# A change to a kernel

A Trainium2 kernel in Tile. Each change is traced through the code before it is run; then its result is given, and at the end why.

## The inputs

From the reference program:

~~~python
D_MODEL = 1024
BATCH = 1
SEQ = 256
DEPTH = 2
GRID_W = 64
CTX_LEN = 256
N_MIXERS = 2
N_A_LAYERS = (DEPTH + N_MIXERS - 1) // N_MIXERS
N_B_LAYERS = DEPTH // N_MIXERS
DN_ALPHA = (2.0 * DEPTH) ** 0.25
DN_BETA = (8.0 * DEPTH) ** -0.25
LN_EPS = 1e-5
CHUNK = 128
ROWS_PER_CHUNK = CHUNK // GRID_W
A_WIDTH = D_MODEL
A_HEADS = 8
A_GROUP = A_WIDTH // A_HEADS
GLA_HEADS = 4
GLA_DK = D_MODEL // 2 // GLA_HEADS
GLA_DV = D_MODEL // GLA_HEADS
GLA_QK = GLA_HEADS * GLA_DK
GLA_V = GLA_HEADS * GLA_DV
GLA_GATE_RANK = 16
GLA_TAU = 16.0
GLA_CHUNK = 64
GLA_IN = 2 * GLA_QK + 2 * GLA_V + 2 * GLA_GATE_RANK
PEER_HEADS = 8
PEER_NKEYS = 128
PEER_EXPERTS = PEER_NKEYS * PEER_NKEYS
PEER_QDIM = 128
PEER_HALF = PEER_QDIM // 2
PEER_TOPK = 16
PEER_BLOCK = 128
CHUNK_2 = 64
PE_DIM = 256
EPS = 1e-6
M_HEADS = 4
M_DK = 256
M_DV = 256
M_QK = M_HEADS * M_DK
M_V = M_HEADS * M_DV
CONV_K = 4
R_HEADS = 4
R_DK = 256
R_DV = 512
R_QK = R_HEADS * R_DK
R_V = R_HEADS * R_DV
def setup_inputs(seed=0):
    out = dict(first_inputs(seed))
    for name, value in second_inputs(seed + 1).items():
        if name != "x":
            out[name + "_2"] = value
    return out
def setup_inputs(seed=0):
    import zlib
    import numpy as np
    out = dict(_drawn_inputs(seed))
    spreads = {}
    factors = {'ctx': 3.191,
     'c_ctx': 4.461,
     'b_mod': 3.118,
     'a_norm_g': 8.0,
     'a_norm_b': 8.0,
     'a_b_s': 22.276,
     'b_w_gate': 2.992,
     'b_gate_bias': 8.0,
     'b_gn_g': 36.356,
     'conv_b_2': 8.0,
     'm_norm_g_2': 3.063,
     'r_norm_g_2': 2.778,
     'b_ff2_2': 3.299,
     'norm3_g_2': 14.737}
    for name, (base, spread) in spreads.items():
        noise = np.random.default_rng([zlib.crc32(name.encode()), seed]).standard_normal(out[name].shape)
        drawn = base * np.exp(spread * noise) if base else spread * noise
        out[name] = __import__('jax').numpy.asarray(drawn.astype(out[name].dtype))
    for name, factor in factors.items():
        out[name] = (out[name] * factor).astype(out[name].dtype)
    return out
~~~

## The kernel

This version passes the check below. Parts that the changes do not touch are left out, as marked.

~~~python
from contextlib import ExitStack
import numpy as np
import concourse.bass as bass
import concourse.tile as tile
import concourse.bacc as bacc
from concourse import mybir
from concourse.bass_utils import run_bass_kernel_spmd
F = mybir.dt.float32
R = mybir.dt.float32r
F16 = mybir.dt.float16
U32 = mybir.dt.uint32
U8 = mybir.dt.uint8
AF = mybir.ActivationFunctionType
OP = mybir.AluOpType
# ... lines 15 to 18 left out
RMS_EPS = 1e-6
# ... lines 20 to 23 left out
LOOK = 2
# ... lines 25 to 34 left out
NIL = Nil()
def drain(gen):
    for _ in gen:
        pass
def braid(main, n_main, side, n_side):
    done = 0.0
    for _ in main:
# ... lines 42 to 45 left out
    for _ in side:
        yield
class Body:
    def __init__(self, nc, tc, sb, ps, dram, order):
        self.nc, self.tc, self.sb, self.pp, self.dram = nc, tc, sb, ps, dram
        self.order = order
        self.dry = order is None
        self.asked = []
        self.cur = self.n_dma = self.n_split = self.live = self.ahead = 0
        self.raw, self.ready = {}, {}
        self.uid = 0
        self.mm, self.tr = nc.tensor.matmul, nc.tensor.transpose
        self.tick, self.due = 0, []
    def t(self, shape, dt=F, tag="", bufs=1):
        if self.dry:
            return NIL
        self.uid += 1
        return self.sb.tile(shape, dt, tag=tag, name=f"{tag}_{self.uid}", bufs=bufs)
    def p(self, shape, tag):
        if self.dry:
            return NIL
        self.uid += 1
        return self.pp.tile(shape, F, tag=tag, name=f"{tag}_{self.uid}", bufs={"acc": 4, "u": 2, "s": 2}[tag])
    def r4(self):
        return self.t([128, 1024], F, "r4", 3)
    def r2(self):
        return self.t([128, 512], F, "k2", 2)
    def r1(self):
        return self.t([128, 256], F, "k1", 6)
    def slot(self, shape, dt=F):
        return self.t(shape, dt, "H", 4)
    def act(self, out, in_, f=AF.Copy, **k):
        self.nc.scalar.activation(out, in_, f, **k)
    def row(self, name, off, n=1024, tile_=None):
        r = self.r4() if tile_ is None else tile_
        if not self.dry:
            a = self.dram[name]
            self.nc.sync.dma_start(r[:, :n], bass.AP(tensor=a.tensor, offset=a.offset + off, ap=[[0, 128], [1, n]]))
        return r
    def later(self, fn, n=1):
        if not self.dry:
            self.due.append((self.tick + n, fn))
    def settle(self, all_=True):
        while self.due and (all_ or any(t <= self.tick for t, _ in self.due)):
            now = [d for d in self.due if all_ or d[0] <= self.tick]
# ... lines 91 to 97 stand in the diff
        assert self.order[self.cur] == (name, i, split)
        o = self.order
        while True:
            while self.n_dma < len(o) and self.live < 4:
                nm, j, _ = o[self.n_dma]
                raw = self.t([128, 1024], F, "raw", 4)
                self.nc.sync.dma_start(raw, self.dram[nm][j])
# ... lines 105 to 111 stand in the diff
                else:
                    h, l = self.t([128, 1024], R, "wh", 3), self.t([128, 1024], R, "wl", 3)
                    self.act(h, raw)
                    self.nc.vector.tensor_sub(l, raw, h.bitcast(F))
                    self.ready[self.n_split] = (h, l)
                    self.live -= 1
                    self.ahead += 1
                self.n_split += 1
                continue
            break
        if split:
            self.ahead -= 1
        else:
            self.live -= 1
        self.tick += 1
        self.settle(False)
        got = self.ready.pop(self.cur)
        self.cur += 1
        return got
    def mm_b(self, ps, w, x, n=128, cols=slice(None)):
        (wh, wl), (xh, xl) = w, x
        for k in range(8):
            a, b = wh[:, k * n:(k + 1) * n], wl[:, k * n:(k + 1) * n]
            self.mm(ps, a, xh[:, k, cols], start=k == 0, stop=False)
            self.mm(ps, a, xl[:, k, cols], start=False, stop=False)
            self.mm(ps, b, xh[:, k, cols], start=False, stop=k == 7)
    def mm_a(self, ps, w, xh, xl, start, stop):
        wh, wl = w
        for t in range(2):
            a, b = xh[:, t * 128:(t + 1) * 128], xl[:, t * 128:(t + 1) * 128]
            for d in range(2):
                self.mm(ps[t][d], a, wh[:, d * 512:(d + 1) * 512], start=start, stop=False)
            for d in range(2):
                self.mm(ps[t][d], a, wl[:, d * 512:(d + 1) * 512], start=False, stop=False)
            for d in range(2):
# ... lines 147 to 156 stand in the diff
        drain(self.gemm_a(*a, **k))
        return self.out
    def xt(self, src, dst, scale=None, shift=None, nk=8, off=0, tag="s"):
        v = self.nc.vector
        pend = None
        for j in range(nk // 2):
            ps = self.p([128, 2, 256], tag)
            for k in range(2):
                for t in range(2):
                    self.tr(ps[:, k, t * 128:(t + 1) * 128], src(t, 2 * j + k), self.ident)
            h, l = dst[0][:, 2 * j:2 * j + 2, off:off + 256], dst[1][:, 2 * j:2 * j + 2, off:off + 256]
            if scale is None:
                y = ps
            else:
                y = self.t([128, 2, 256], F, "k2", 2)
                for k in range(2):
                    s = scale(2 * j + k)
                    if shift is None:
                        v.tensor_scalar(y[:, k], ps[:, k], s, None, op0=OP.mult)
                    else:
                        v.tensor_scalar(y[:, k], ps[:, k], s, shift(2 * j + k), op0=OP.mult, op1=OP.add)
            self.act(h, y)
            if pend is not None:
                v.tensor_sub(*pend)
            pend = (l, y, h.bitcast(F))
            yield
        v.tensor_sub(*pend)
    def xt_tiles(self):
        return self.t([128, 8, 256], R, "xth"), self.t([128, 8, 256], R, "xtl")
    def rstd(self, out, var, eps, n=1):
        self.nc.vector.tensor_scalar(out, var, eps, None, op0=OP.add)
        self.nc.gpsimd.tensor_tensor(out, out, self.mhalf if n == 1 else self.mhalf4, op=OP.pow)
    def norm(self, x, n=1024):
        v = self.nc.vector
        nb = max(1, n // 512)
        st, mv = self.t([128, 2, 6], F, "st", 2), self.t([128, 2], F, "mv", 2)
# ... lines 193 to 210 left out
        self.col = self.t([128, self.n_col], F, "col")
# ... lines 212 to 216 left out
        self.xl, self.xc = self.t([128, 2, 1024], F, "xl"), self.t([128, 2, 1024], F, "xc")
        self.ident = self.cst[:, 0:128]
        self.upper = self.cst[:, 128:256]
# ... lines 220 to 231 left out
    def c(self, name, a=0, n=None):
        o, w = COLS[name]
        n = w - a if n is None else n
        return self.col[:, o + a:o + a + n]
    def mods(self, i, j, tag="s"):
        v = self.nc.vector
        ps = self.p([128, 256], tag)
        bias = self.k1()
# ... lines 240 to 246 left out
        row = self.k1()
# ... lines 248 to 252 left out
        tp = self.p([128, 2, 128], tag)
# ... lines 254 to 280 left out
    def mixer0(self):
# ... lines 282 to 285 left out
        xh, xl = self.slot([128, 8, 512], R), self.slot([128, 8, 512], R)
        drain(self.mods(0, 0))
        drain(self.mods(0, 1))
        for s in (0, 1):
            drain(self.xt(lambda t, k: X[s][:, t, k * 128:(k + 1) * 128], (xh, xl),
                          lambda k: self.mT[:, 0, 1, k, s:s + 1], lambda k: self.mT[:, 0, 0, k, s:s + 1], off=256 * s))
        V, U = self.slot([128, 4, 1024]), self.slot([128, 4, 1024])
        def group(name, g, x):
            ps = [self.p([128, 512], "acc") for _ in range(4)]
            for kp in range(4):
                wh, wl = self.W(name, g * 4 + kp)
                for k in range(2):
                    a, b = wh[:, k * 512:(k + 1) * 512], wl[:, k * 512:(k + 1) * 512]
                    for t in range(4):
                        c = slice(t * 128, (t + 1) * 128)
                        first, last = kp + k == 0, kp == 3 and k == 1
# ... lines 302 to 305 left out
        gr, br = self.row("a_g", 0), self.row("a_b", 0)
# ... lines 307 to 313 left out
        for t in range(4):
            mv, r = self.t([128, 2], F, "mv", 2), self.t([128, 1], F, "rs", 2)
# ... lines 316 to 320 left out
        drain(self.mods(0, 2))
# ... lines 322 to 333 left out
        for s in (0, 1):
            drain(self.xt(lambda t, k: U[:, 2 * s + t, k * 128:(k + 1) * 128], (uh, ul), off=256 * s, tag="u"))
        gs = [self.row_of(0, 2, s) for s in range(2)]
        for g in (0, 1):
# ... lines 338 to 345 left out
            if g == 0:
                drain(self.mods(0, 3))
                drain(self.mods(0, 4))
    def hat_xt(self, x, fold, space=None):
        if space is None:
            xt = self.xt_tiles()
        else:
            sp = self.slot([128, 2, 8, 256], R)
            xt = (sp[:, 0], sp[:, 1])
        yield from self.xt(lambda t, k: x[:, t, k * 128:(k + 1) * 128], xt, *fold)
        self.xt_out = xt
    def routing(self, li, x):
        v, nc, dry = self.nc.vector, self.nc, self.dry
        pk = {n: self.t([128, 256], F16, "pk" + n) for n in ("i1", "i2", "wh", "wl")}
        self.pk = pk
        v16 = self.t([128, 2, 8, 2, 16], F, "v16")
        iu = self.t([128, 2, 8, 2, 16], U32, "iu")
        tv = self.t([128, 2, 8, 16], F, "tv")
        tp = self.t([128, 2, 8, 16], U32, "tp")
        keys = self.t([128, 256], F, "keys")
# ... lines 366 to 424 left out
        vw = lambda a, pat, **k: a if dry else a.rearrange(pat, **k)
# ... lines 426 to 441 left out
        gf = self.t([128, 2, 256], F, "r4", 3)
# ... lines 443 to 458 left out
        I = []
# ... lines 460 to 489 left out
            v.tensor_sub(pk["wl"][:, c], ps[:, 2], pk["wh"][:, c])
# ... lines 491 to 493 left out
        for pr in range(n // 2):
# ... lines 495 to 503 left out
    def gate(self, piece, H):
# ... lines 505 to 520 left out
        def mult(t0, ps):
# ... lines 522 to 546 left out
        for i, _ in enumerate(main):
# ... lines 548 to 572 left out
    def peer(self, li, x, sides=None):
# ... lines 574 to 576 left out
        def with_side(gen, n, key):
            if key in sides:
                gen = braid(gen, n, *sides[key])
            drain(gen)
# ... lines 581 to 589 left out
        acc = self.accs()
# ... lines 591 to 596 left out
        g2 = self.gate(2, hs(2))
# ... lines 598 to 616 left out
    def gla_gates(self, x, wsp):
        nc, v = self.nc, self.nc.vector
        gw = self.k1()
# ... lines 620 to 623 left out
        ps = self.p([32, 256], "s")
        self.mm_b(ps, (gh, gl), x, n=32)
# ... lines 626 to 628 left out
        for d in range(2):
# ... lines 630 to 632 left out
            A, M = self.r4v(), self.r4v()
            for hp in range(2):
                ps = self.p([128, 2, 256], "s")
                for k in range(2):
                    h = 2 * hp + k
                    self.mm(ps[:, k], wg[:, h * 128:(h + 1) * 128], gT, start=True, stop=True)
                    bias = self.c("gbT", d * 4 + h, 1)
# ... lines 640 to 658 left out
    def k1(self):
        return self.t([128, 256], F, "k1", 6)
# ... lines 661 to 674 left out
    def gla_ctx(self, x):
        nc, v = self.nc, self.nc.vector
        A = self.slot([128, 5632])
# ... lines 678 to 680 left out
        self.S = self.t([128, 2, 4, 256], F, "xc")
# ... lines 682 to 688 left out
        ps = self.accs()
        gemm = self.gemm_a("bv", 0, x, ps=ps)
        for _ in range(3):
            next(gemm)
            yield
        for d in gates:
# ... lines 695 to 712 left out
            if d == 0:
                drain(gemm)
# ... lines 715 to 732 left out
    def gla_lat(self, x):
        nc, v = self.nc, self.nc.vector
        C = self.slot([128, 5632])
        view = lambda o, n, pat, **k: C[:, o:o + n] if self.dry else C[:, o:o + n].rearrange(pat, **k)
# ... lines 737 to 750 left out
        ps = self.accs()
# ... lines 752 to 802 left out
        drain(gv)
# ... lines 804 to 806 left out
        ps = self.run_a("br", 0, x)
# ... lines 808 to 813 left out
        cm = self.t([128, 2, 2, 128], U8, "k1", 6)
# ... lines 815 to 838 left out
        ps = self.accs()
        for h in range(4):
            a0, a1 = att(h, 0), att(h, 1)
            Q0, Q1 = K[0][1], K[1][1]
            for t in range(2):
# ... lines 844 to 852 left out
                for n, (l, j) in enumerate(todo):
                    self.mm(o, l, vh[j], start=False, stop=n == 2)
        for t in range(2):
            y = self.r4()
            self.head_norm([ps[t][h // 2][:, (h % 2) * 256:(h % 2 + 1) * 256] for h in range(4)], y, LN_EPS)
            v.tensor_mul(rr[:, t], rr[:, t], y)
        xt = self.xt_tiles()
        drain(self.xt(lambda t, k: rr[:, t, k * 128:(k + 1) * 128], xt))
        return self.run_a("bout", 0, xt)
    def head_norm(self, ps, out, eps, scale=None):
        v, n = self.nc.vector, len(ps)
        w = 1024 // n if n == 4 else 512
        st, mv = self.t([128, 4, 6], F, "hst", 2), self.t([128, 4, 2], F, "hmv", 2)
        for h in range(n):
            v.bn_stats(st[:, h], ps[h])
            v.bn_aggr(mv[:, h], st[:, h:h + 1])
        r, nb = self.t([128, 4], F, "hr", 2), self.t([128, 4], F, "hnb", 2)
        var = mv[:, :, 1]
        if scale is not None:
            v.tensor_mul(nb, var, scale)
            v.tensor_mul(nb, nb, scale)
            var = nb
        self.rstd(r, var, eps, 4)
        if scale is not None:
            v.tensor_mul(r, r, scale)
        v.scalar_tensor_tensor(nb, mv[:, :, 0], -1.0, r, op0=OP.mult, op1=OP.mult)
        w = None
        for h in range(n):
            o = out[h] if isinstance(out, list) else out[:, h * 256:(h + 1) * 256]
            if h % 2:
# ... lines 883 to 913 stand in the diff
            for k in range(8):
# ... lines 915 to 1033 stand in the diff
            for t in range(2):
# ... lines 1035 to 1090 stand in the diff
                v.tensor_mul(f, f, f)
                v.tensor_sub(l, f, h.bitcast(F))
                fq.append((h, l))
            if n >= 2:
# ... lines 1095 to 1118 stand in the diff
                o = x[:, t, c * 512:(c + 1) * 512]
                self.nc.vector.tensor_add(o, o, ps[t][c])
    def gated(self, ps, out, br, ng, f):
        v = self.nc.vector
        for t in range(2):
            for c in range(2):
                o = out[:, t, c * 512:(c + 1) * 512]
                v.tensor_add(o, ps[t][c], br[:, c * 512:(c + 1) * 512])
                self.act(o, o, f)
            if ng is not None:
                self.nc.gpsimd.tensor_tensor(out[:, t], out[:, t], ng, op=OP.mult)
    def scores(self, p, qk, h):
        for k in range(2):
            q, kk = qk[:, 2 * h + k, :], qk[:, 8 + 2 * h + k, :]
            self.mm(p[:, 0:256], kk[:, 0:128], q, start=k == 0, stop=k == 1)
        for k in range(2):
            q, kk = qk[:, 2 * h + k, :], qk[:, 8 + 2 * h + k, :]
            self.mm(p[:, 256:384], kk[:, 128:256], q[:, 128:256], start=k == 0, stop=k == 1)
N_IN = 12296
RV_OFF = 4096 + 8 + 2048
GM_OFF = RV_OFF + 4096
COLS = {}
def _cols(parts):
    o = 0
    out = []
    for n, a in parts:
        a = a.reshape(128, -1)
        COLS[n] = (o, a.shape[1])
        o += a.shape[1]
        out.append(a)
    return np.ascontiguousarray(np.concatenate(out, axis=1))
# ... lines 1150 to 1163 left out
def body(b, out):
# ... lines 1165 to 1173 left out
    drain(b.hat_xt(b.xc, b.fold(0, 3, 0, 1)))
# ... lines 1175 to 1182 left out
    acc = b.peer(0, b.xt_out, {"v0": (mods1((0, 5), (1, 0), (1, 1)), 30),
                               "v2": (braid(mods1((1, 2)), 10, late1(), 10), 10)})
    if STAGE == "cffn":
        for t in range(2):
            for d in range(2):
                b.act(b.xl[:, t, d * 512:(d + 1) * 512], acc[t][d])
        return dump(b.xl)
    def late2():
        yield from b.hat_xt(b.xc, b.fold(1, 0, 1, 1), True)
    sides = {"u0": (b.post(b.xc, acc, (0, 5, 1), None, 1), 30), "v0": (mods1((1, 3), (1, 4), (1, 5)), 30),
             "v2": (late2(), 8)}
    acc = b.peer(0, b.xt_out, sides)
    xc = b.xt_out
    ctx = b.gla_ctx(xc)
    post = b.post(b.xl, acc, (0, 5, 0), None, 0)
    drain(post)
    if STAGE == "xbhat":
        return dump(b.xl)
    drain(ctx)
    drain(b.hat_xt(b.xl, b.fold(1, 0, 1, 0)))
    b.affine(b.xl, 1, nc.gpsimd)
    ps = b.gla_lat(b.xt_out)
    drain(b.post(b.xl, ps, (1, 2, 0), None, 0))
    if STAGE == "xa1hat":
        return dump(b.xl)
    drain(b.hat_xt(b.xl, b.fold(1, 3, 2, 0)))
    b.affine(b.xl, 2, nc.gpsimd)
    acc = b.peer(1, b.xt_out)
    drain(b.post(b.xl, acc, (1, 5, 0), None, 0))
    b.affine(b.xl, 3, v)
    if STAGE == "xb1":
        return dump(b.xl)
    b.rot = b.t([128, 2048], F, "xc")
# ... lines 1216 to 1226 stand in the diff
    f32 = np.float32
    a["x"], a["ctx"] = _tiles(I["x"][0]), _tiles(I["ctx"][0])
    a["cT"] = np.ascontiguousarray(np.stack([_tcol(I["c"][0]), _tcol(I["c_ctx"])], axis=-1))
    bm = np.zeros((12, 4, 32, 256), f32)
    bm[:, :, 0] = bm[:, :, 1] = I["b_mod"].reshape(12, 4, 256)
    a["b_mod"] = bm.reshape(12, 128, 256)
    col = [("lngT", np.concatenate([_tcol(I["ln_g"][i, j]) for i in range(2) for j in range(2)], axis=1)),
           ("lnbT", np.concatenate([_tcol(I["ln_b"][i, j]) for i in range(2) for j in range(2)], axis=1)),
           ("bsT", I["a_b_s"][0].T),
# ... lines 1236 to 1243 stand in the diff
    for L in range(2):
        for j in range(2):
            bif[0:4, L * 2 + j] = b2[L, 4096 + 4 * j:4100 + 4 * j]
    col.append(("bif", bif))
    a["col"] = _cols(col)
    eye = np.eye(128, dtype=f32)
    r = np.arange(128)
    a["cst"] = np.ascontiguousarray(np.concatenate([
        eye, np.where(r[:, None] > r[None, :], f32(-1e30), f32(0)).astype(f32)], axis=1))
    a["iota"] = np.ascontiguousarray(np.broadcast_to(np.arange(128, dtype=f32), (128, 128)))
    for i in range(2):
        a[f"mod{i}"] = _kunits(I["w_mod"][i])
        a[f"wq{i}"] = _cunits(I["p_w_q"][i])
        a[f"u{i}"] = np.ascontiguousarray(I["p_u"][i].reshape(128, 128, 8, 128).transpose(1, 3, 2, 0)).reshape(128, 128, 1024)
        a[f"v{i}"] = np.ascontiguousarray(I["p_v"][i].reshape(128, 128, 1024).transpose(1, 0, 2))
    ky = np.zeros((2, 128, 256), f32)
    for i in range(2):
        for s in range(2):
            ky[i, s * 64:(s + 1) * 64, s * 128:(s + 1) * 128] = I["p_keys"][i, s].T
    a["keys"] = ky
    a["ain"], a["aout"] = _junits(I["a_w_in"][0]), _junits(I["a_w_out"][0])
    a["wsT"] = np.ascontiguousarray(I["a_w_s"][0].transpose(2, 0, 1))
    a["ln_g"], a["ln_b"] = I["ln_g"].reshape(-1), I["ln_b"].reshape(-1)
    a["a_g"], a["a_b"] = I["a_norm_g"].reshape(-1), I["a_norm_b"].reshape(-1)
    w = I["b_w_in"][0]
    a["bq"], a["bk"], a["bv"], a["br"] = _cunits(w[:, 0:512]), _cunits(w[:, 512:1024]), _kunits(w[:, 1024:2048]), _kunits(w[:, 2048:3072])
    a["bgl"] = np.ascontiguousarray(w[:, 3072:3104].reshape(8, 128, 32).transpose(1, 0, 2)).reshape(128, 256)
    wg = np.zeros((2, 32, 512), f32)
# ... lines 1272 to 1276 left out
    ns = np.zeros((128, 4, 128), f32)
    for h in range(4):
        ns[h, h] = -1.0
# ... lines 1280 to 1284 left out
    gam = [np.where(df >= 0, np.exp(np.maximum(df, 0) * lg[h]) / 16.0, 0.0) for h in range(4)]
# ... lines 1286 to 1288 left out
    for L in range(2):
# ... lines 1290 to 1304 left out
    dry = Body(NIL, NIL, NIL, NIL, NIL, None)
    dry.n_cst, dry.n_col = n_cst, n_col
    body(dry, NIL)
    nc = bacc.Bacc("TRN2", target_bir_lowering=False, num_devices=1)
    dram = {n: nc.dram_tensor(f"in_{n}", v.shape, F, kind="ExternalInput").ap() for n, v in a.items()}
    out = nc.dram_tensor("out", (128, 2, 1024), F, kind="ExternalOutput").ap()
    with tile.TileContext(nc) as tc, ExitStack() as st:
        sb = st.enter_context(tc.tile_pool(name="sb", bufs=1))
        ps = st.enter_context(tc.tile_pool(name="ps", bufs=1, space=bass.MemoryType.PSUM))
# ... lines 1314 to 1321 left out
~~~

## The check

Each version is built for the chip and then run in the instruction-level simulator with its race detector on. The run must end, and the outputs must be finite and agree with the reference within bounds. A version can fail by a data race, a semaphore race, a deadlock, NaN or inf, wrong values, a read of memory that it has not written, or a refusal by the build. The simulator fills memory that was never written with NaN and refuses most reads of bytes that still belong to an earlier tile. Tile gives a tile its slot at its first write; tiles of one tag take their slots in the order in which the code first writes them, while other ready work may be reordered; a deadlock over slots is found when the kernel is built.

## Change 1, to the kernel above

~~~diff
--- before.py
+++ after.py
@@ -91,7 +91,7 @@
             self.due = [d for d in self.due if not (all_ or d[0] <= self.tick)]
             for _, fn in now:
                 fn()
-    def W(self, name, i, split=True):
+    def W(self, name, i, split=True, grow=True):
         if self.dry:
             self.asked.append((name, i, split))
             return (NIL, NIL) if split else NIL
@@ -105,7 +105,7 @@
                 self.raw[self.n_dma] = raw
                 self.n_dma += 1
                 self.live += 1
-            if self.n_split < self.n_dma and self.ahead <= LOOK:
+            if self.n_split < self.n_dma and self.ahead <= (LOOK if grow else 0):
                 raw = self.raw.pop(self.n_split)
                 if not o[self.n_split][2]:
                     self.ready[self.n_split] = raw
@@ -147,10 +147,11 @@
                 self.mm(ps[t][d], b, wh[:, d * 512:(d + 1) * 512], start=False, stop=stop)
     def accs(self):
         return [[self.p([128, 512], "acc") for _ in range(2)] for _ in range(2)]
-    def gemm_a(self, name, first, x, kd=8, ps=None, split_x=None):
-        ps = self.accs() if ps is None else ps
+    def gemm_a(self, name, first, x, kd=8, ps=None):
         for k in range(kd):
-            self.mm_a(ps, self.W(name, first + k), x[0][:, k, :], x[1][:, k, :], k == 0, k == kd - 1)
+            w = self.W(name, first + k)
+            ps = self.accs() if ps is None else ps
+            self.mm_a(ps, w, x[0][:, k, :], x[1][:, k, :], k == 0, k == kd - 1)
             yield
         self.out = ps
     def run_a(self, *a, **k):
@@ -883,31 +884,48 @@
                 self.act(o, ps[h], AF.Identity, bias=nb[:, h:h + 1], scale=r[:, h:h + 1])
             else:
                 v.tensor_scalar(o, ps[h], mv[:, h, 0:1], r[:, h:h + 1], op0=OP.subtract, op1=OP.mult)
-    def rms(self, x):
-        xs = []
-        for t in range(2):
-            scr, y = self.r4(), self.r4()
-            ss = self.t([128, 1], F, "rs", 2)
-            self.act(scr, x[:, t], AF.Square, scale=1.0 / 32, accum_out=ss)
-            self.rstd(ss, ss, RMS_EPS)
-            self.nc.vector.tensor_scalar(y, x[:, t], ss, None, op0=OP.mult)
-            xs.append(y)
-        return xs
-    def rms_xt(self, x, name, L, xt):
-        xs = self.rms(x)
-        drain(self.xt(lambda t, k: xs[t][:, k * 128:(k + 1) * 128], xt, lambda k: self.c(name, L * 8 + k, 1)))
-        return xt
-    def block2(self, L, x):
+    def rms(self, x, g):
+        v, ys, ss = self.nc.vector, [], []
+        for t in range(2):
+            y, s = self.r4(), self.t([128, 1], F, "rs", 2)
+            self.act(y, x[:, t], AF.Square, scale=1.0 / 32, accum_out=s)
+            self.rstd(s, s, RMS_EPS)
+            ys.append(y)
+            ss.append(s)
+        for d in range(2):
+            c = slice(d * 512, (d + 1) * 512)
+            for t in range(2):
+                v.scalar_tensor_tensor(ys[t][:, c], x[:, t, c], ss[t], g[:, c], op0=OP.mult, op1=OP.mult)
+        return ys
+    def rms_xt(self, x, g, xt):
+        ys = self.rms(x, g)
+        return self.xt(lambda t, k: ys[t][:, k * 128:(k + 1) * 128], xt)
+    def fresh_a(self, name, first, xg, xt):
+        g = self.gemm_a(name, first, xt)
+        next(xg)
+        for _ in range(3):
+            next(xg)
+            next(g)
+            next(g)
+        drain(xg)
+        drain(g)
+        return self.out
+    def vw(self, a, pat, **k):
+        return a if self.dry else a.rearrange(pat, **k)
+    def steps(self, gen, n, gap=1):
+        def go():
+            if next(gen, self) is not self:
+                self.later(go, gap)
+        self.later(go, n)
+    def m_gates(self, L, xt):
         nc, v = self.nc, self.nc.vector
-        xt = self.rms_xt(x, "n1", L, self.xt_tiles())
-        def view(a_, o_, n_, pat_, **k):
-            return a_ if self.dry else a_[:, o_:o_ + n_].rearrange(pat_, **k)
         gw = self.k1()[:, 0:64]
         nc.sync.dma_start(gw, self.dram["gif"][L])
         gh, gl = self.t([128, 8, 8], R, "k1", 6), self.t([128, 8, 8], R, "k1", 6)
-        gf = gw if self.dry else gw.rearrange("p (k n) -> p k n", k=8)
+        gf = self.vw(gw, "p (k n) -> p k n", k=8)
         self.act(gh, gf)
         v.tensor_sub(gl, gf, gh.bitcast(F))
+        yield
         gp = self.p([4, 2, 256], "s")
         for s in range(2):
             c = slice(4 * s, 4 * s + 4)
@@ -915,119 +933,125 @@
                 self.mm(gp[:, s], gh[:, k, c], xt[0][:, k], start=k == 0, stop=False)
                 self.mm(gp[:, s], gh[:, k, c], xt[1][:, k], start=False, stop=False)
                 self.mm(gp[:, s], gl[:, k, c], xt[0][:, k], start=False, stop=k == 7)
-        ga, gb, gm_, gz, one = (self.k1()[0:4] for _ in range(5))
-        v.memset(one, 1.0)
+        yield
+        g2, g3 = self.t([4, 2, 256], F, "v16"), self.t([4, 2, 256], F, "iu")
+        ga, gz, gb, one = g2[:, 0], g2[:, 1], g3[:, 0], g3[:, 1]
         bi, bf = self.c("bif", L * 2, 1)[0:4], self.c("bif", L * 2 + 1, 1)[0:4]
+        nc.gpsimd.memset(one, 1.0)
         self.act(ga, gp[:, 1], AF.Abs, bias=bf)
         self.act(ga, ga, AF.Exp, scale=-1.0)
         self.act(ga, ga, AF.Ln, bias=1.0)
         v.tensor_scalar(gb, gp[:, 1], bf, 0.0, op0=OP.add, op1=OP.min)
+        yield
         v.tensor_sub(gb, gb, ga)
         v.tensor_tensor_scan(gz, one, gb, 0.0, op0=OP.mult, op1=OP.add)
         v.tensor_scalar(ga, gp[:, 0], bi, None, op0=OP.add)
         v.tensor_sub(ga, ga, gz)
-        v.tensor_tensor_scan(gm_, one, ga, 0.0, op0=OP.mult, op1=OP.max)
-        v.tensor_add(gz, gz, gm_)
+        v.tensor_tensor_scan(self.gm, one, ga, 0.0, op0=OP.mult, op1=OP.max)
+        v.tensor_add(gz, gz, self.gm)
+        yield
         tp = self.p([128, 2, 2, 4], "s")
         for j, a in enumerate((ga, gz)):
             for t in range(2):
                 self.tr(tp[:, j, t, :], a[:, t * 128:(t + 1) * 128], self.ident[0:4, 0:4])
-        aT, em = self.t([128, 2, 4], F, "aT"), self.t([128, 2, 4], F, "em")
-        v.tensor_copy(aT, tp[:, 0])
-        self.act(em, tp[:, 1], AF.Exp, scale=-1.0)
-        As = self.slot([128, 5632])
-        A, sT = view(As, 0, 4096, "p (n t) -> p n t", n=16), view(As, 4096, 1536, "p (h t) -> p h t", h=4)
-        for n in range(16):
-            ps = self.p([128, 256], "u")
-            self.mm_b(ps, self.W(f"cm{L}", n), xt)
-            cv, o = self.r2(), self.k1()
-            v.memset(cv[:, 0:3], 0.0)
+        v.tensor_copy(self.aT, tp[:, 0])
+        self.act(self.em, tp[:, 1], AF.Exp, scale=-1.0)
+        yield
+        for h in range(4):
+            p = self.p([128, 384], "s")
+            ns = self.rot[0:4, 1536 + h * 128:1536 + (h + 1) * 128]
+            self.mm(p[:, 0:256], ns, self.gm, start=True, stop=False)
+            self.mm(p[:, 0:128], self.ident, self.upper, start=False, stop=True)
+            self.mm(p[:, 256:384], ns, self.gm[:, 128:256], start=True, stop=False)
+            self.mm(p[:, 256:384], self.ident, self.upper, start=False, stop=True)
+            s = self.sT[:, h]
+            self.act(s[:, 0:256], p[:, 0:256], AF.Exp, bias=self.aT[:, 0, h:h + 1])
+            self.act(s[:, 256:384], p[:, 256:384], AF.Exp, bias=self.aT[:, 1, h:h + 1])
+            yield
+    def m_scores(self, A, h):
+        p = self.p([128, 384], "s")
+        self.scores(p, A, h)
+        s = self.sT[:, h]
+        self.later(lambda: self.nc.vector.scalar_tensor_tensor(s, p, 1.0 / 16, s, op0=OP.mult, op1=OP.mult))
+    def weighted(self, S, val, t):
+        ps = [self.p([128, val(0, 0).shape[-1]], g) for g in "uuss"]
+        for h in range(4):
+            if t == 0:
+                self.mm(ps[h], S[:, h, 0:128], val(0, h), start=True, stop=True)
+            else:
+                self.mm(ps[h], S[:, h, 128:256], val(0, h), start=True, stop=False)
+                self.mm(ps[h], S[:, h, 256:384], val(1, h), start=False, stop=True)
+        return ps
+    def m_out(self, mv, mo):
+        v = self.nc.vector
+        for t in range(2):
+            ps = self.weighted(self.sT, lambda j, h: mv[:, j, h, :], t)
+            yield
+            den = self.t([128, 4], F, "den", 2)
+            for h in range(4):
+                self.act(den[:, h:h + 1], ps[h][:, 256:257], AF.Abs)
+            v.tensor_tensor(den, den, self.em[:, t], op=OP.max)
+            v.reciprocal(den, den)
+            y = self.r4()
+            self.head_norm([p[:, 0:256] for p in ps], y, RMS_EPS, den)
+            yield
+            v.tensor_mul(mo[:, t], mo[:, t], y)
+            yield
+    def r_out(self, rv, rg):
+        v = self.nc.vector
+        for t in range(2):
+            ps = self.weighted(self.sR, lambda j, h: rv[:, j, h * 512:(h + 1) * 512], t)
+            yield
+            y1, y2 = self.r4(), self.r4()
+            self.head_norm(ps, [y1[:, 0:512], y1[:, 512:1024], y2[:, 0:512], y2[:, 512:1024]], RMS_EPS)
+            yield
+            v.tensor_mul(rg[:, t, 0:1024], rg[:, t, 0:1024], y1)
+            self.nc.gpsimd.tensor_tensor(rg[:, t, 1024:2048], rg[:, t, 1024:2048], y2, op=OP.mult)
+            yield
+    def block2(self, L, x):
+        nc, v = self.nc, self.nc.vector
+        vw = self.vw
+        xt = self.xt_tiles()
+        xg = self.rms_xt(x, self.row("n_g", (L * 3) * 1024), xt)
+        self.gm = self.t([4, 256], F, "keys")
+        self.aT, self.em = self.t([128, 2, 4], F, "aT"), self.t([128, 2, 4], F, "em")
+        As, B = self.slot([128, 5632]), self.slot([128, 4104])
+        A, self.sT = vw(As[:, 0:4096], "p (n t) -> p n t", n=16), vw(As[:, 4096:5632], "p (h t) -> p h t", h=4)
+        mv, mo = vw(B[:, 0:2056], "p (t h e) -> p t h e", t=2, h=4), vw(B[:, 2056:4104], "p (t e) -> p t e", t=2)
+        br = self.row("b_in", L * N_IN + 2048)
+        nc.gpsimd.memset(mv[:, :, :, 256:257], 1.0)
+        ps = self.fresh_a(f"kmv{L}", 0, xg, xt)
+        for t in range(2):
+            for c in range(2):
+                v.tensor_tensor(mv[:, t, 2 * c:2 * c + 2, 0:256], vw(ps[t][c], "p (h e) -> p h e", h=2),
+                                vw(br[:, c * 512:(c + 1) * 512], "p (h e) -> p h e", h=2), op=OP.add)
+        if not self.dry:
+            self.steps(self.m_gates(L, xt), 1)
+        def conv1(n, ps):
+            cv = self.r2()
+            nc.gpsimd.memset(cv[:, 0:3], 0.0)
             self.act(cv[:, 3:259], ps, AF.Identity, bias=self.c("bcm", L * 16 + n, 1))
+            self.later(lambda: conv2(n, cv))
+        def conv2(n, cv):
+            o = self.k1()
             w = lambda j: self.c("cw", (L * 4 + j) * 16 + n, 1)
             v.tensor_scalar(o, cv[:, 0:256], w(0), self.c("cb", L * 16 + n, 1), op0=OP.mult, op1=OP.add)
             for j in range(1, 4):
                 v.scalar_tensor_tensor(o, cv[:, j:j + 256], w(j), o, op0=OP.mult, op1=OP.add)
-            self.act(A[:, n, :], o, AF.Silu)
-        B = self.slot([128, 4104])
-        mv = view(B, 0, 2056, "p (t h e) -> p t h e", t=2, h=4)
-        mo = view(B, 2056, 2048, "p (t e) -> p t e", t=2)
-        v.memset(mv[:, :, :, 256:257], 1.0)
-        br = self.row("b_in", L * N_IN + 2048)
-        ps = self.run_a(f"kmv{L}", 0, xt)
-        for t in range(2):
-            for c in range(2):
-                o = mv[:, t, 2 * c:2 * c + 2, 0:256]
-                if not self.dry:
-                    v.tensor_tensor(o, ps[t][c].rearrange("p (h e) -> p h e", h=2),
-                                    br[:, c * 512:(c + 1) * 512].rearrange("p (h e) -> p h e", h=2), op=OP.add)
-        br = self.row("b_in", L * N_IN + 3072)
-        ng = self.row("mn_g", L * 1024)
+            self.later(lambda: self.act(A[:, n, :], o, AF.Silu))
+        for h in range(4):
+            for n in (2 * h, 2 * h + 1, 8 + 2 * h, 9 + 2 * h):
+                ps = self.p([128, 256], "u")
+                self.mm_b(ps, self.W(f"cm{L}", n), xt)
+                self.later(lambda n=n, ps=ps: conv1(n, ps))
+            self.later(lambda h=h: self.m_scores(A, h), 5)
+        br, ng = self.row("b_in", L * N_IN + 3072), self.row("mn_g", L * 1024)
         ps = self.run_a(f"kmo{L}", 0, xt)
         self.gated(ps, mo, br, ng, AF.Sigmoid)
-        nums = {}
-        DS = []
-        for h in range(4):
-            p = self.p([128, 384], "s")
-            ns = self.rot[0:4, 1536 + h * 128:1536 + (h + 1) * 128]
-            self.mm(p[:, 0:256], ns, gm_, start=True, stop=False)
-            self.mm(p[:, 0:128], self.ident, self.upper, start=False, stop=True)
-            self.mm(p[:, 256:384], ns, gm_[:, 128:256], start=True, stop=False)
-            self.mm(p[:, 256:384], self.ident, self.upper, start=False, stop=True)
-            Dm = self.t([128, 384], F, "k2", 2)
-            self.act(Dm[:, 0:256], p[:, 0:256], AF.Exp, bias=aT[:, 0, h:h + 1])
-            self.act(Dm[:, 256:384], p[:, 256:384], AF.Exp, bias=aT[:, 1, h:h + 1])
-            p = self.p([128, 384], "s")
-            self.scores(p, A, h)
-            s = sT[:, h]
-            v.scalar_tensor_tensor(s, p, 1.0 / 16, Dm, op0=OP.mult, op1=OP.mult)
-            DS.append(s)
-        for t in range(2):
-            ps = [self.p([128, 257], "acc") for _ in range(4)]
-            for h in range(4):
-                if t == 0:
-                    self.mm(ps[h], DS[h][:, 0:128], mv[:, 0, h, :], start=True, stop=True)
-                else:
-                    self.mm(ps[h], DS[h][:, 128:256], mv[:, 0, h, :], start=True, stop=False)
-                    self.mm(ps[h], DS[h][:, 256:384], mv[:, 1, h, :], start=False, stop=True)
-            den = self.t([128, 4], F, "den", 2)
-            for h in range(4):
-                self.act(den[:, h:h + 1], ps[h][:, 256:257], AF.Abs)
-            v.tensor_tensor(den, den, em[:, t], op=OP.max)
-            v.reciprocal(den, den)
-            y = self.r4()
-            self.head_norm([p[:, 0:256] for p in ps], y, RMS_EPS, den)
-            v.tensor_mul(mo[:, t], mo[:, t], y)
-        Ds = self.slot([128, 5632])
-        Dq, sR = view(Ds, 0, 4096, "p (n t) -> p n t", n=16), view(Ds, 4096, 1536, "p (h t) -> p h t", h=4)
-        cos, sin = self.rot[:, 1024:1280], self.rot[:, 1280:1536]
-        for n in range(8):
-            p1, p2 = self.p([128, 256], "u"), self.p([128, 256], "u")
-            self.mm_b(p1, self.W(f"cr{L}", 2 * n), xt)
-            self.mm_b(p2, self.W(f"cr{L}", 2 * n + 1), xt)
-            b1, b2 = (self.c("bcr", L * 16 + 2 * n + j, 1) for j in range(2))
-            o1, o2 = Dq[:, 2 * n, :], Dq[:, 2 * n + 1, :]
-            t1, t2 = self.k1(), self.k1()
-            v.scalar_tensor_tensor(t1, p1, b1, cos, op0=OP.add, op1=OP.mult)
-            v.scalar_tensor_tensor(t2, p2, b2, sin, op0=OP.add, op1=OP.mult)
-            v.tensor_sub(o1, t1, t2)
-            t1, t2 = self.k1(), self.k1()
-            v.scalar_tensor_tensor(t1, p1, b1, sin, op0=OP.add, op1=OP.mult)
-            v.scalar_tensor_tensor(t2, p2, b2, cos, op0=OP.add, op1=OP.mult)
-            v.tensor_add(o2, t1, t2)
-        Ym = self.slot([128, 2, 8, 256], R)
-        ym = (Ym[:, 0], Ym[:, 1])
-        drain(self.xt(lambda t, k: mo[:, t, k * 128:(k + 1) * 128], ym))
-        RS = []
-        for h in range(4):
-            p = self.p([128, 384], "s")
-            self.scores(p, Dq, h)
-            s = sR[:, h]
-            gam = self.rot[:, h * 256:(h + 1) * 256]
-            v.tensor_mul(s[:, 0:256], p[:, 0:256], gam)
-            v.tensor_mul(s[:, 256:384], p[:, 256:384], gam[:, 0:128])
-            RS.append(s)
+        if not self.dry:
+            self.steps(self.m_out(mv, mo), 1)
         rv = self.slot([128, 2, 2048])
-        rg = self.slot([128, 2, 2048])
+        Ym = None
         for g in range(2):
             br = self.row("b_in", L * N_IN + RV_OFF + g * 1024)
             ps = self.run_a(f"krv{L}", g * 8, xt)
@@ -1035,56 +1059,93 @@
                 for c in range(2):
                     o = slice(g * 1024 + c * 512, g * 1024 + (c + 1) * 512)
                     v.tensor_add(rv[:, t, o], ps[t][c], br[:, c * 512:(c + 1) * 512])
+            if g == 0:
+                Ds = self.slot([128, 5632])
+                Ym = self.slot([128, 2, 8, 256], R)
+                if not self.dry:
+                    self.steps(self.xt(lambda t, k: mo[:, t, k * 128:(k + 1) * 128], (Ym[:, 0], Ym[:, 1])), 1)
+        ym = (Ym[:, 0], Ym[:, 1])
+        Dq, self.sR = vw(Ds[:, 0:4096], "p (n t) -> p n t", n=16), vw(Ds[:, 4096:5632], "p (h t) -> p h t", h=4)
+        cos, sin = self.rot[:, 1024:1280], self.rot[:, 1280:1536]
+        def rope(n, p):
+            b1, b2 = (self.c("bcr", L * 16 + 2 * n + j, 1) for j in range(2))
+            for o, op, f1, f2 in ((Dq[:, 2 * n, :], OP.subtract, cos, sin), (Dq[:, 2 * n + 1, :], OP.add, sin, cos)):
+                t1, t2 = self.k1(), self.k1()
+                v.scalar_tensor_tensor(t1, p[:, 0], b1, f1, op0=OP.add, op1=OP.mult)
+                v.scalar_tensor_tensor(t2, p[:, 1], b2, f2, op0=OP.add, op1=OP.mult)
+                v.tensor_tensor(o, t1, t2, op=op)
+        def r_scores(h):
+            p = self.p([128, 384], "s")
+            self.scores(p, Dq, h)
+            def decay():
+                s, gam = self.sR[:, h], self.rot[:, h * 256:(h + 1) * 256]
+                v.tensor_mul(s[:, 0:256], p[:, 0:256], gam)
+                v.tensor_mul(s[:, 256:384], p[:, 256:384], gam[:, 0:128])
+            self.later(decay)
+        for h in range(4):
+            for n in (h, 4 + h):
+                p = self.p([128, 2, 256], "u")
+                for j in range(2):
+                    self.mm_b(p[:, j], self.W(f"cr{L}", 2 * n + j), xt)
+                self.later(lambda n=n, p=p: rope(n, p))
+            self.later(lambda h=h: r_scores(h), 3)
+        rg = self.slot([128, 2, 2048])
         for g in range(2):
-            br = self.row("b_in", L * N_IN + RV_OFF + 2048 + g * 1024)
-            ng = self.row("rn_g", L * 2048 + g * 1024)
+            br, ng = self.row("b_in", L * N_IN + RV_OFF + 2048 + g * 1024), self.row("rn_g", L * 2048 + g * 1024)
             ps = self.run_a(f"krg{L}", g * 8, xt)
             self.gated(ps, rg[:, :, g * 1024:(g + 1) * 1024], br, ng, AF.Silu)
-        for t in range(2):
-            ps = [self.p([128, 512], "acc") for _ in range(4)]
-            for h in range(4):
-                e = slice(h * 512, (h + 1) * 512)
-                if t == 0:
-                    self.mm(ps[h], RS[h][:, 0:128], rv[:, 0, e], start=True, stop=True)
-                else:
-                    self.mm(ps[h], RS[h][:, 128:256], rv[:, 0, e], start=True, stop=False)
-                    self.mm(ps[h], RS[h][:, 256:384], rv[:, 1, e], start=False, stop=True)
-            y1, y2 = self.r4(), self.r4()
-            self.head_norm(ps, [y1[:, 0:512], y1[:, 512:1024], y2[:, 0:512], y2[:, 512:1024]], RMS_EPS)
-            v.tensor_mul(rg[:, t, 0:1024], rg[:, t, 0:1024], y1)
-            nc.gpsimd.tensor_tensor(rg[:, t, 1024:2048], rg[:, t, 1024:2048], y2, op=OP.mult)
+        if not self.dry:
+            self.steps(self.r_out(rv, rg), 1)
+        br = self.row("b_in", L * N_IN + GM_OFF)
+        ps = self.run_a(f"kgm{L}", 0, xt)
+        self.settle()
         G = self.slot([128, 2, 2, 1024])
-        for j, nm in enumerate(("kgm", "kgr")):
-            br = self.row("b_in", L * N_IN + GM_OFF + j * 1024)
-            ps = self.run_a(f"{nm}{L}", 0, xt)
-            self.gated(ps, G[:, j], br, None, AF.Sigmoid)
+        self.gated(ps, G[:, 0], br, None, AF.Sigmoid)
         ps = self.run_a(f"kbm{L}", 0, ym)
         for t in range(2):
             for c in range(2):
                 o = G[:, 0, t, c * 512:(c + 1) * 512]
                 v.tensor_mul(o, o, ps[t][c])
         yh, yl = self.slot([128, 16, 256], R), self.slot([128, 16, 256], R)
-        drain(self.xt(lambda t, k: rg[:, t, k * 128:(k + 1) * 128], (yh, yl), nk=16))
+        if not self.dry:
+            self.steps(self.xt(lambda t, k: rg[:, t, k * 128:(k + 1) * 128], (yh, yl), nk=16), 1)
+        br = self.row("b_in", L * N_IN + GM_OFF + 1024)
+        ps = self.run_a(f"kgr{L}", 0, xt)
+        self.gated(ps, G[:, 1], br, None, AF.Sigmoid)
         ps = self.run_a(f"kbr{L}", 0, (yh, yl), kd=16)
-        for t in range(2):
-            for c in range(2):
+        for c in range(2):
+            for t in range(2):
                 o = G[:, 1, t, c * 512:(c + 1) * 512]
                 v.tensor_mul(o, o, ps[t][c])
                 v.tensor_add(o, o, G[:, 0, t, c * 512:(c + 1) * 512])
+        self.settle()
+        pp = self.pos_gemm(L)
         xm = self.xt_tiles()
-        drain(self.xt(lambda t, k: G[:, 1, t, k * 128:(k + 1) * 128], xm))
-        ps = self.run_a(f"kout{L}", 0, xm)
+        ps = self.fresh_a(f"kout{L}", 0, self.xt(lambda t, k: G[:, 1, t, k * 128:(k + 1) * 128], xm), xm)
         self.add_to(x, ps)
-        xt = self.rms_xt(x, "n2", L, self.xt_tiles())
+        xt = self.xt_tiles()
+        xg = self.rms_xt(x, self.row("n_g", (L * 3 + 1) * 1024), xt)
+        acc, fq, pre = self.accs(), [], []
+        next(xg)
+        pre = [(self.p([128, 256], "u"), self.W(f"cff{L}", n, grow=n == 0)) for n in range(2)]
+        for j in range(4):
+            next(xg, None)
+            for ps, (wh, wl) in pre:
+                for k in (2 * j, 2 * j + 1):
+                    a, b = wh[:, k * 128:(k + 1) * 128], wl[:, k * 128:(k + 1) * 128]
+                    self.mm(ps, a, xt[0][:, k], start=k == 0, stop=False)
+                    self.mm(ps, a, xt[1][:, k], start=False, stop=False)
+                    self.mm(ps, b, xt[0][:, k], start=False, stop=k == 7)
         br = self.row("b_ff2", L * 1024)
         for t in range(2):
             nc.gpsimd.tensor_tensor(x[:, t], x[:, t], br, op=OP.add)
-        acc = self.accs()
-        fq = []
         for n in range(34):
             if n < 32:
-                ps = self.p([128, 256], "u")
-                self.mm_b(ps, self.W(f"cff{L}", n), xt)
+                if n < 2:
+                    ps = pre[n][0]
+                else:
+                    ps = self.p([128, 256], "u")
+                    self.mm_b(ps, self.W(f"cff{L}", n), xt)
                 f, h, l = self.k1(), self.t([128, 256], R, "ah", 3), self.t([128, 256], R, "al", 3)
                 self.act(f, ps, AF.Relu, bias=self.c("bff", L * 32 + n, 1))
                 self.act(h, f, AF.Square)
@@ -1095,24 +1156,29 @@
                 h, l = fq.pop(0)
                 self.mm_a(acc, self.W(f"kff{L}", n - 2), h, l, n == 2, n == 33)
         self.add_to(x, acc)
-        pt = self.slot([128, 2, 2, 256], R)
-        pr = self.t([128, 2, 256], F, "k2", 2)
-        nc.sync.dma_start(pr, self.dram["pT"][L])
-        self.act(pt[:, 0], pr)
-        v.tensor_sub(pt[:, 1], pr, pt[:, 0].bitcast(F))
-        pp = self.slot([128, 2, 1024])
-        ps = self.run_a(f"kpe{L}", 0, (pt[:, 0], pt[:, 1]), kd=2)
-        for t in range(2):
-            for c in range(2):
-                self.act(pp[:, t, c * 512:(c + 1) * 512], ps[t][c])
-        xt = self.rms_xt(x, "n3", L, self.xt_tiles())
-        ps = self.run_a(f"kpg{L}", 0, xt)
+        xt = self.xt_tiles()
+        xg = self.rms_xt(x, self.row("n_g", (L * 3 + 2) * 1024), xt)
+        ps = self.fresh_a(f"kpg{L}", 0, xg, xt)
         for t in range(2):
             for c in range(2):
                 s, o = self.r2(), slice(c * 512, (c + 1) * 512)
                 self.act(s, ps[t][c], AF.Sigmoid)
                 v.tensor_mul(s, s, pp[:, t, o])
                 v.tensor_add(x[:, t, o], x[:, t, o], s)
+    def pos_gemm(self, L):
+        pr = self.t([128, 2, 256], F, "k2", 2)
+        self.nc.sync.dma_start(pr, self.dram["pT"][L])
+        ps = self.accs()
+        for k in range(2):
+            h, l = self.t([128, 256], R, "ah", 3), self.t([128, 256], R, "al", 3)
+            self.act(h, pr[:, k])
+            self.nc.vector.tensor_sub(l, pr[:, k], h.bitcast(F))
+            self.mm_a(ps, self.W(f"kpe{L}", k), h, l, k == 0, k == 1)
+        pp = self.slot([128, 2, 1024])
+        for t in range(2):
+            for c in range(2):
+                self.act(pp[:, t, c * 512:(c + 1) * 512], ps[t][c])
+        return pp
     def add_to(self, x, ps):
         for t in range(2):
             for c in range(2):
@@ -1216,11 +1282,9 @@
     nc.sync.dma_start(b.rot, b.dram["rot"])
     for L in range(2):
         b.block2(L, b.xl)
-    fg = b.row("final_g", 0)
-    xs = b.rms(b.xl)
+    ys = b.rms(b.xl, b.row("final_g", 0))
     for t in range(2):
-        v.tensor_mul(b.xl[:, t], xs[t], fg)
-        nc.sync.dma_start(out[:, t], b.xl[:, t])
+        nc.sync.dma_start(out[:, t], ys[t])
 def kernel(**I):
     I = {k: np.asarray(v) for k, v in I.items()}
     a = {}
@@ -1236,8 +1300,8 @@
            ("gbT", _tcol(I["b_gate_bias"][0].reshape(-1)))]
     b2 = I["b_in_2"]
     tc2 = lambda m: np.concatenate([_tcol(m[L]) for L in range(2)], axis=1)
-    col += [("n1", tc2(I["norm1_g_2"])), ("n2", tc2(I["norm2_g_2"])), ("n3", tc2(I["norm3_g_2"])),
-            ("bcm", tc2(b2[:, 0:2048])), ("bcr", tc2(b2[:, 4104:6152])), ("cb", tc2(I["conv_b_2"])),
+    a["n_g"] = np.stack([I[f"norm{j}_g_2"] for j in (1, 2, 3)], axis=1).reshape(-1)
+    col += [("bcm", tc2(b2[:, 0:2048])), ("bcr", tc2(b2[:, 4104:6152])), ("cb", tc2(I["conv_b_2"])),
             ("cw", np.concatenate([_tcol(I["conv_w_2"][L, j]) for L in range(2) for j in range(4)], axis=1)),
             ("bff", tc2(I["b_ff1_2"]))]
     bif = np.zeros((128, 4), f32)
~~~

### Trace

1. Hunks in order:
 - `W` gains `grow`.
 - `gemm_a` calls `W` before `accs()` and loses `split_x`.
 - `rms` and `rms_xt` take a gain row (tag r4, 3 slots) and return a generator.
 - New helpers are `fresh_a`, `vw`, `steps`, `m_gates`, `m_scores`, `weighted`, `m_out` and `r_out`.
 - Gate temporaries move from k1 to v16, iu and keys. `sT` holds the decay in place.
 - Conv, scores, outputs and transposes are deferred by `later`.
 - The H slots are reordered: As, B, rv, Ds, Ym, rg, G, yh, yl, pp.
 - `weighted` uses PSUM tags u,u,s,s instead of acc.
 - The first two cff units are prefetched in `pre`.
 - `pos_gemm` moves before kout and uses ah/al.
 - The final norm goes out from `ys`. Columns n1 to n3 become DRAM array `n_g`.

2. `fresh_a`: is each `l` written before its matmul? The first `next(xg)` writes h of pair 0 and leaves its subtraction pending. Each loop trip runs the next pair and then `v.tensor_sub(*pend)` for the previous one. Trip 1 finishes l of pair 0 and then runs k=0,1. Trip 3 finishes l of pair 2 and runs k=4,5. `drain(xg)` finishes pair 3, then k=6,7 run. Each s tile is read by its subtraction one pair later, so at most two are live, with 2 slots.

3. `pre` follows the same pattern: one `next`, then at j=0 pair 1 and l of pair 0, and k=0,1. At j=3, `next(xg, None)` runs the last subtraction and then k=6,7. Both u tiles stay live, in 2 slots. The loop reads `pre[0]` at n=0, before n=2 first writes a new u tile.

4. Weights: wh and wl have 3 slots. `W(cff,0)` splits until ahead=3 (units 0, 1, 2) and leaves ahead=2. Would the second call split unit 3 into unit 0's slot before unit 0's matmuls are emitted? `self.ahead <= (LOOK if grow else 0)` is 2<=0, false, so it does not. Unit 1 is already in `ready`; ahead becomes 1. At n=2 the call splits units 3 and 4 into slots of units 0 and 1, whose matmuls are all emitted. No cycle.

5. Fetch order: the dry pass asks kmv, cm, kmo, krv, cr, krg, kgm, kbm, kgr, kbr, kpe, kout, cff0, cff1, then cff/kff, then kpg. No deferred function calls `W`, so skipping `steps` in the dry pass changes nothing in `asked`. `val(0, 0).shape` is reached only in real mode.

6. Ticks, with T at the end of kmv. m_gates steps: T+1 gh/gl, T+2 gp, T+3 activations, T+4 scans, T+5 aT/em, T+6 to T+9 the decays of h=0..3. Head 0's cm units run at T+1 to T+4. The last gets conv1 at T+5, conv2 at T+6 and Silu at T+7. `m_scores(A, 0)` is due at T+4+5=T+9, after both A and decay 0 (T+6). Head 3 is due at T+21 and its product at T+22. All deferred work precedes the matmul of its own tick, because `W` settles first.

7. PSUM in that span: conv1(n) reads its u tile in the settle of W(n+1), before the next u write. gp is read at T+3 and T+4, tp at T+5. At T+9 decay 3's s tile is read at once, and the score tile is read at T+10. Two slots suffice. k2 holds cv(n) from one tick to the next, at most two. k1 carries gw, gh, gl and short-lived o tiles, within 6.

8. Gate temporaries: g2 and g3 are [4,2,256] fp32, 2048 bytes, equal to v16 and iu (2*8*2*16*4 = 2048). gm is 1024 bytes, like keys. `one` is memset on gpsimd before both scans; ga, gb and gz are written before reads. gm is written at T+4 and read by the decay matmuls from T+6. The gpsimd memsets target SBUF, legal for that engine.

9. `sT` in place: the exponentials cover columns 0:256 and 256:384. The product p/16*s then overwrites s, the same value as the old Dm form. gp, p and the rope tile hold consecutive groups in one bank. The Trainium skill's PSUM page warns that a start clears the bank's bits, not its data. Each earlier group has finished before the next start, so nothing is lost.

10. m_out: kmo ends at T+24 and gated writes mo. t=0 takes T+25 to T+27, t=1 takes T+28 to T+30, and the generator ends at T+31, within krv g=0 (T+25..T+32). The Ym transpose starts at T+33, after mo is final, and ends at T+37. During T+25..T+32 nothing else asks for u or s. r4 holds br and one y, at most two.

11. H, 4 slots: B is first written before As. At T+32 rv joins; Ym joins at T+33, giving B, As, rv, Ym. As was last read at T+28. mo is last read at T+36, mv at T+28. Ds is first written by rope after T+41, into a freed slot. rg then makes rv, Ym, Ds, rg. Is G blocked? r_out takes 6 steps plus its end inside the 8 ticks of kgm, then `self.settle()` runs, so rv and Ds are released before G is written. yh and yl are first written at the first kgr tick. Ym was last read by kbm, so G, rg, yh, yl fit. pp comes after kbr and takes rg's or yh's slot.

12. Retention: n=h and n=4+h write indices 2h, 2h+1, 8+2h and 9+2h, exactly what `scores` reads. rope is due 1 tick after its second unit, `r_scores` 3, decay 4. Head 3's decay lands 4 ticks into krg, long before r_out. r_out uses y1, y2 and br: r4 holds three. t=1's y tiles follow the emitted multiplies of t=0.

13. The 16-block transpose of rg has 8 yields plus a final step. Steps 1 to 8 fall in kgr, and step 9 in the settle of `W(kbr,0)`. Pair 7 is read at k=14,15, after that.

14. `rms`: Square with scale 1/32 sums to the mean. The r4 tiles are g, y0 and y1: exactly three. The next row waits for the products, which `rms` emits before returning. At kmv that row is br; later it is b_ff2, emitted after the transposes. `x += br` follows the reads of x. `n_g` stacks as [L,3,1024], matching `(L * 3 + j) * 1024`. The subtraction in `xt` has one PSUM and one SBUF operand, within the skill's one-PSUM-input limit for VectorE.

15. `pos_gemm`: both ah/al pairs fit 3 slots. pr[:, k] has 256 columns, as `mm_a` reads. acc tiles of kbr are read before, and pp is copied before kout's acc tiles are written. pp survives the FF, which uses no H slot. The final DMA reads ys after both halves are written.

16. New SBUF is nil: Dm and pt disappear and col shrinks. Whether an omitted line still names n1 or `split_x` cannot be seen; every printed caller is converted.

17. Nothing found leads to a failure. The riskiest access is G's first write against four live H tiles, closed by `self.settle()` before `G = self.slot(...)`. Next is the doubled weight hold in `pre`, closed by `grow=n == 0`. The forecast is a pass.

Verdict before the run: it passes the check (chance of passing: 87 in 100).

### Result

The version passed the check.

## Why change 1 passed

A near version deadlocked:

~~~text
DeadlockException: Deadlock detected!
Tile wh_6425_37647 (needed by I-37649, InstActivation from kernel.py::78) is waiting for a slot of tag 'wh' of pool 'sb' (bufs=3); all of that tag's slots are held by wh_6402_37571, wh_6405_37589, wh_6421_37640.
Tile raw_6427_37651 (needed by I-37652, InstDMACopy from kernel.py::104) is waiting for a slot of tag 'raw' of pool 'sb' (bufs=4); all of that tag's slots are held by raw_6401_37556, raw_6404_37575, raw_6407_37593, raw_6423_37644.
If the tiles on a line above must be live at the same time, raise bufs= for their tag or give some of them another tag.
  line 1375, in kernel: with tile.TileContext(nc) as tc, ExitStack() as st:
~~~

From that version to this one:

~~~diff
--- before.py
+++ after.py
@@ -92,5 +92,5 @@
             for _, fn in now:
                 fn()
-    def W(self, name, i, split=True):
+    def W(self, name, i, split=True, grow=True):
         if self.dry:
             self.asked.append((name, i, split))
@@ -106,5 +106,5 @@
                 self.n_dma += 1
                 self.live += 1
-            if self.n_split < self.n_dma and self.ahead <= LOOK:
+            if self.n_split < self.n_dma and self.ahead <= (LOOK if grow else 0):
                 raw = self.raw.pop(self.n_split)
                 if not o[self.n_split][2]:
@@ -1128,5 +1128,5 @@
         acc, fq, pre = self.accs(), [], []
         next(xg)
-        pre = [(self.p([128, 256], "u"), self.W(f"cff{L}", n)) for n in range(2)]
+        pre = [(self.p([128, 256], "u"), self.W(f"cff{L}", n, grow=n == 0)) for n in range(2)]
         for j in range(4):
             next(xg, None)
~~~

The tightest place is the prefetch of the first two feed-forward weights. `wh` and `wl` have 3 slots. The call `W(cff,0)` raises `ahead` from 2 to 3, so units 0, 1 and 2 are split, and returns with 2. None of unit 0's or unit 1's matmuls is emitted before the `for j in range(4)` loop, which follows both calls. With `grow=False` the second call tests `self.ahead <= 0`, splits nothing, takes unit 1 from `ready` and leaves 1. The call at n=2 then splits two more units into slots whose matmuls are all emitted.

The near version tested `self.ahead <= LOOK` on the second call as well: 2 <= 2, so it wrote a fourth `wh` tile before unit 0's matmuls. The message shows `wh_6425` needed by an `InstActivation`, with all three slots held; these are likely units 0, 1 and 2. The raw line follows from the same stall: `raw_6401`, likely the source of `wh_6425`, cannot be released, so `raw_6427` finds no slot.

The rule comes from the message, the given slot behaviour and the order that `tc.manual_schedule()` fixes in this kernel: a tag's later tile needs a free slot, and here each engine issues in the order written, so that tile's first write holds up the later `xt` copies on its engine, which the holders' matmuls need, and the build found no slot that would come free.

On a chip. No chip run of this version is shown, and a pass in the simulator leaves that open.

The trace in hindsight. The forecast was right. Step 4 decided it: it followed `ahead` through 3, 2, 1 and back to a split of two, and asked exactly the question the near version failed on. Step 17 ranked it second, after G's slot, though it is the place a run proves fragile.

Step 11 has one false detail: "yh and yl are first written at the first kgr tick". Only yh is; `xt` holds the subtraction in `pend`, so yl is first written at the second kgr tick. The slot count of G, rg, yh, yl is unchanged.

Step 1 is also loose where it says that `rms` and `rms_xt` both "return a generator". Only `rms_xt` does; `rms` runs at once and returns the list `ys`, which is what step 14 relies on when it says that the products are emitted before `rms` returns.

Step 16 left open whether an omitted line still names n1 or `split_x`; the pass settles that for this build.

To carry over. When a prefetch takes several weight units before emitting any of their matmuls, count the slots held by units taken but unused plus those split ahead, at each call, against the tag's `bufs`.
